# A change to a kernel

A Trainium2 kernel in raw Bass. Each change is traced through the code before it is run; then its result is given, and at the end why.

## The inputs

From the reference program:

~~~python
D_MODEL = 1024
BATCH = 1
SEQ = 512
DEPTH = 2
LRU_WIDTH = D_MODEL
LRU_BLOCKS = 8
LRU_BLOCK_W = LRU_WIDTH // LRU_BLOCKS
CONV_W = 4
LRU_C = 8.0
MLA_HEADS = 8
QK_NOPE = 128
QK_ROPE = 64
QK_HEAD = QK_NOPE + QK_ROPE
V_HEAD = D_MODEL // MLA_HEADS
Q_RANK = 256
KV_RANK = 128
ROPE_THETA = 10000.0
Q_BLOCK = 128
D_FF = -(-8 * D_MODEL // (3 * 256)) * 256
EPS = 1e-6
D_IN = LRU_WIDTH + Q_RANK + KV_RANK + QK_ROPE + 2 * D_MODEL
IN_SPLIT_POINTS = (LRU_WIDTH,
                   LRU_WIDTH + Q_RANK,
                   LRU_WIDTH + Q_RANK + KV_RANK,
                   LRU_WIDTH + Q_RANK + KV_RANK + QK_ROPE,
                   LRU_WIDTH + Q_RANK + KV_RANK + QK_ROPE + D_MODEL)
DEPTH_2 = 1
D_MIX = D_MODEL
MLSTM_WIDTH = D_MIX // 2
MLSTM_HEADS = 4
MLSTM_HEAD_DIM = MLSTM_WIDTH // MLSTM_HEADS
MLSTM_CHUNK = 64
CONV_WIDTH = 4
POOL_WIDTH = D_MIX - MLSTM_WIDTH
POOL_WINDOWS = (2, 4, 8, 16)
POOL_GROUPS = len(POOL_WINDOWS)
N_EXPERTS = 32
TOP_K = 4
def setup_inputs(seed=0):
    out = dict(first_inputs(seed))
    for name, value in second_inputs(seed + 1).items():
        if name != "x":
            out[name + "_2"] = value
    return out
def setup_inputs(seed=0):
    import zlib
    import numpy as np
    out = dict(_drawn_inputs(seed))
    spreads = {}
    factors = {'lru_ba': 8.0,
     'lru_bx': 4.388,
     'q_norm_g': 8.0,
     'kv_norm_g': 5.631,
     'ig_b_2': 64.0,
     'b_gate_2': 8.0,
     'b_up_2': 24.771,
     'b_down_2': 8.0,
     'head_norm_g_2': 2.855}
    for name, (base, spread) in spreads.items():
        noise = np.random.default_rng([zlib.crc32(name.encode()), seed]).standard_normal(out[name].shape)
        drawn = base * np.exp(spread * noise) if base else spread * noise
        out[name] = __import__('jax').numpy.asarray(drawn.astype(out[name].dtype))
    for name, factor in factors.items():
        out[name] = (out[name] * factor).astype(out[name].dtype)
    return out
~~~

## The kernel

This version passes the check below. Parts that the changes do not touch are left out, as marked.

~~~python
from contextlib import ExitStack
import numpy as np
import concourse.bass as bass
from concourse import mybir
F32 = mybir.dt.float32
F32R = mybir.dt.float32r
BF16 = mybir.dt.bfloat16
I32 = mybir.dt.int32
U32 = mybir.dt.uint32
ACT = mybir.ActivationFunctionType
ALU = mybir.AluOpType
AX = mybir.AxisListType
P = 128
D = 1024
S = 512
KD = D // P
NT = S // P
# ... lines 18 to 30 left out
V_BADA, V_CW, V_CB, V_BA, V_BX, V_AP, V_QG, V_KVG = 0, 48, 80, 88, 96, 104, 112, 114
NVEC = 115
K_ID, K_J2, K_ONE = 0, 128, 256
K_INVF, K_SG, K_PH, K_E6, K_E5, K_MOD = 384, 385, 386, 387, 388, 389
K_KEPT = 390
K_MASK, K_TRI, K_LT = 390, 518, 646
# ... lines 37 to 41 left out
SLOT = 2048
class Signals:
    def __init__(self, nc, ctx, names, at, tag=""):
        self.sem = {n: ctx.enter_context(nc.semaphore(n + tag)) for n in names.split()}
        self.count = {n: 0 for n in self.sem}
        self.at, self.known = at, dict(at)
    def inc(self, name, number=None, also=(), n=1):
        self.count[name] += n
        for key in [(name, number), *also]:
            self.at[key] = (name, self.count[name])
        return self.sem[name], n
    def event(self, name, number=None):
        sem, value = self.known[name, number] if self.known else (next(iter(self.sem)), 1)
        return self.sem[sem], value
    def last(self, name):
        return self.sem[name], self.count[name]
FIRST_ADA = 8
OWN_AFTER = [("kv", 0)] + [("ga", i) for i in range(4)] + [("gb", i) for i in range(4)] + [("out", i) for i in range(3)] + [("fi", j) for j in range(1, 5)]
NEXT_AFTER = [("fi", j) for j in range(5, NF)] + [("fo", j) for j in range(KD)] + [("fi", NF + j) for j in range(1, NF)]
def layer_chunks(l):
# ... lines 62 to 69 left out
    ada = {}
    if l == 0:
        ada = {c: ("own", FIRST_ADA + n) for n, c in enumerate(OWN_AFTER)}
# ... lines 73 to 77 left out
W_INDEX = {(k, i): n for n, (k, i, _) in enumerate(W_CHUNKS)}
class Part:
    def __init__(self, sg, l, chunks, prev, used, hi):
        self.sg, self.l, self.chunks, self.prev, self.used, self.hi = sg, l, chunks, prev, used, hi
        self.pieces = [c for c in chunks if c[2]]
        self.position = {c[:2]: n for n, c in enumerate(chunks)}
        self.ada = [c[:2] for c in chunks if not c[2]]
# ... lines 85 to 87 left out
    def raw(self, n):
# ... lines 89 to 100 left out
    kind, i, _ = L.pieces[n]
# ... lines 102 to 107 left out
    kind, i, _ = L.pieces[n]
# ... lines 109 to 116 left out
    for kind, i, _ in W_CHUNKS:
# ... lines 118 to 125 left out
def split3(pe, out, lhi, llo, rhi, rlo, start, stop):
    pe.matmul(out, lhi, rhi, start=start, stop=False)
    pe.matmul(out, lhi, rlo, start=False, stop=False)
    return pe.matmul(out, llo, rhi, start=False, stop=stop)
def column_sums(pe, out, sq, one, first, last):
    for t in range(NT):
        ins = pe.matmul(out[:, t:t + 1], sq[:, t * P:(t + 1) * P], one[:, 0:1], start=first and t == 0, stop=last, skip_group_check=True)
    return ins
def spread(pe, out, cols, ident):
    for t in range(NT):
        ins = pe.matmul(out[:, t * P:(t + 1) * P], cols[:, t:t + 1].broadcast_to([P, P]), ident, start=True, stop=True)
    return ins
def log1p(v, sg, sem, out, u, s, p):
    v.tensor_scalar(s, u, 2.0, None, ALU.add).then_inc(*sg.inc(sem))
    v.wait_ge(*sg.last(sem))
    v.reciprocal(s, s).then_inc(*sg.inc(sem))
# ... lines 142 to 150 left out
        v.wait_ge(*sg.last(sem))
        v.tensor_scalar(out, out, 1.0 / n, None, ALU.add).then_inc(*sg.inc(sem))
        v.wait_ge(*sg.last(sem))
    v.scalar_tensor_tensor(out, out, 2.0, s, ALU.mult, ALU.mult).then_inc(*sg.inc(sem))
# ... lines 155 to 162 stand in the diff
    sp.dma_start(m["vec"][:], W["vecs"][l]).then_inc(*sg.inc("vec_in", n=16))
    by_k = lambda name: W[name][l].rearrange("(k p) n -> p k n", p=P)
    w_in, w_out = by_k("w_in"), by_k("w_out")
    w_fi, w_fo = by_k("w_ffn_in"), by_k("w_ffn_out")
# ... lines 167 to 181 stand in the diff
        raw = m["RAW"][:, slot, :]
        by256 = raw.rearrange("p (k n) -> p k n", k=KD)
        if kind in ("own", "next"):
            w_ada = W["w_ada"][l + (kind == "next")].rearrange("(k p) n -> p k n", p=P)
            sp.dma_start(by256, w_ada[:, :, i * 256:(i + 1) * 256]).then_inc(*sg.inc(f"raw_in{slot}", also=[("raw", n)], n=16))
            continue
        if kind in ("lru", "q", "ga", "gb"):
            c = {"lru": 0, "q": C_Q, "ga": C_GA, "gb": C_GB}[kind] + i * 256
            parts = [(by256, w_in[:, :, c:c + 256])]
        elif kind == "kv":
# ... lines 192 to 194 left out
        elif kind == "uq":
            parts = []
            for k in range(2):
                dst = raw[:, k * 1024:(k + 1) * 1024].rearrange("p (h n) -> p h n", h=4)
# ... lines 199 to 213 left out
        for dst, src in parts:
            sp.dma_start(dst, src).then_inc(*sg.inc(f"raw_in{slot}", also=[("raw", n)], n=16))
# ... lines 216 to 220 left out
SCALE = (NOPE + ROPE) ** -0.5
def layer_act(act, L, after, start, m, b):
    K, X, HH, sg = m["K"], m["X"], m["HH"], L.sg
    fed = [AHEAD if L.prev else 0]
    def feed(upto):
        while fed[0] <= min(upto, len(W_CHUNKS) - 1):
            high(act, m, L, fed[0])
            fed[0] += 1
    def square(t, k):
        if (t, k) >= (1, 2):
# ... lines 231 to 256 stand in the diff
        act.wait_ge(*sg.event("gate_pre", i))
        if i:
            act.wait_ge(*sg.event("lru_done", i - 1))
        act.wait_ge(*sg.event("hb"))
        hb = m["hb"]
        for n in range(2):
            blk = 2 * i + n
            act.activation(m["tr"][:, n, :], b[4 + 2 * n][:], ACT.Tanh, scale=0.5, bias=hb[:, blk:blk + 1])
            ins = act.activation(m["ti"][:, n, :], b[5 + 2 * n][:], ACT.Tanh, scale=0.5, bias=hb[:, 8 + blk:9 + blk])
        ins.then_inc(*sg.inc("act_out", ("lru_tanh", i)))
        act.wait_ge(*sg.event("act_out", ("lru_tanh", i)))
        for n in range(2):
            r = hb[:, 16 + 2 * i + n:17 + 2 * i + n]
            ins = act.activation(m["la"][:, n, :], m["tr"][:, n, :], ACT.Exp, scale=r, bias=r)
# ... lines 271 to 281 left out
    for n, (kind, i, _) in enumerate(W_CHUNKS):
# ... lines 283 to 286 left out
        if kind == "lru":
            for j in range(2):
                act.wait_ge(*sg.event("acc", g + j))
                if i:
                    act.wait_ge(*sg.event("xc", 2 * i + j - 2))
                act.activation(m["xpad"][:, j, 3:3 + S], b[(g + j) % 4][:], ACT.Copy).then_inc(*sg.inc("act_free", g + j, also=[("free", g + j)]))
# ... lines 293 to 333 left out
    for h in range(-2, HEADS):
        if 0 <= h + 1 < HEADS:
            for q in Q_ORDER:
# ... lines 337 to 340 left out
                act.activation(m["P2"][:, (h + 1) % 2, P_AT[q]:P_AT[q] + w], score_bank(b, q), ACT.Exp,
                                       bias=m["nm"][:, n % 8:n % 8 + 1], scale=SCALE,
                                       accum_out=m["sum"][:, n % 8:n % 8 + 1]).then_inc(*sg.inc("act_exp", n))
# ... lines 344 to 392 left out
def layer_dve(v, L, after, start, m, b):
    f = lambda t: t.bitcast(F32)
    K, X, HH, HL, vec, mod, sg = m["K"], m["X"], m["HH"], m["HL"], m["vec"], m["mod"], L.sg
    fed, nw = [AHEAD if L.prev else 0], [AHEAD if L.prev else 0]
    def ada():
        c = fed[0]
        r = L.ada.index(L.chunks[c][:2])
        v.wait_ge(*sg.event("raw", c))
        if r >= 2:
            v.wait_ge(*sg.event("ada_col", r - 2))
        acc, raw = m["acc"][:, r % 2, :], m["RAW"][:, L.raw(c), :]
        v.tensor_scalar(acc, raw[:, 0:256], m["c"][:, 0:1], None, ALU.mult).then_inc(*sg.inc("step_dve"))
        v.wait_ge(*sg.last("step_dve"))
        for k in range(1, KD):
            ins = v.scalar_tensor_tensor(acc, raw[:, k * 256:(k + 1) * 256], m["c"][:, k:k + 1], acc, ALU.mult, ALU.add)
            if k < KD - 1:
                ins.then_inc(*sg.inc("step_dve"))
                v.wait_ge(*sg.last("step_dve"))
        ins.then_inc(*sg.inc("raw_used", c, also=[("ada_acc", r)]))
        fed[0] += 1
    def feed(upto):
        while nw[0] <= min(upto, len(W_CHUNKS) - 1):
            if not L.chunks[fed[0]][2]:
                ada()
                continue
            low(v, m, L, nw[0])
            nw[0] += 1
            fed[0] += 1
    def modulate(bank, lo, hi, *also):
        v.tensor_tensor(mod[:, lo:hi], bank[:, lo:hi], vec[:, V_BADA + lo:V_BADA + hi], ALU.add).then_inc(*sg.inc("step_dve"))
        v.wait_ge(*sg.last("step_dve"))
        for a, e, x, op in ((8, 16, 1.0, ALU.add), (16, 24, 0.5, ALU.mult), (32, 40, 1.0, ALU.add)):
            a, e = max(a, lo), min(e, hi)
            if a < e:
                v.tensor_scalar(mod[:, a:e], mod[:, a:e], x, None, op).then_inc(*sg.inc("step_dve"))
                v.wait_ge(*sg.last("step_dve"))
# ... lines 429 to 461 stand in the diff
    ap = vec[:, V_AP:V_AP + 8]
    v.tensor_scalar(sm[:, 16:24], ap, -1.0, None, ALU.mult).then_inc(*sg.inc("step_dve"))
    v.wait_ge(*sg.last("step_dve"))
    v.tensor_tensor(sm[:, 0:8], ap, sm[:, 16:24], ALU.max).then_inc(*sg.inc("dve_out", "absa", also=[("absa", None)]))
    v.wait_ge(*sg.event("act_out", "expa"))
    log1p(v, sg, "step_dve", sm[:, 24:32], sm[:, 8:16], sm[:, 32:40], sm[:, 40:48])
    v.tensor_scalar(sm[:, 16:24], sm[:, 16:24], 0.0, None, ALU.max).then_inc(*sg.inc("step_dve"))
    v.wait_ge(*sg.last("step_dve"))
    v.tensor_tensor(sm[:, 24:32], sm[:, 24:32], sm[:, 16:24], ALU.add).then_inc(*sg.inc("step_dve"))
    v.wait_ge(*sg.last("step_dve"))
    v.tensor_scalar(hb[:, 16:24], sm[:, 24:32], -LRU_C / 2, None, ALU.mult)
    v.tensor_scalar(hb[:, 24:32], sm[:, 24:32], LRU_C / 2, None, ALU.mult).then_inc(*sg.inc("dve_out", "hb", also=[("hb", None)]))
    def lru_head(i):
        g = FIRST_GROUP["lru", i]
        for j in range(2):
# ... lines 477 to 482 left out
            v.tensor_scalar(xc, pad[:, 0:S], cw(0), vec[:, V_CB + blk:V_CB + blk + 1], ALU.mult, ALU.add).then_inc(*sg.inc("step_dve"))
            v.wait_ge(*sg.last("step_dve"))
            v.scalar_tensor_tensor(xc, pad[:, 1:1 + S], cw(1), xc, ALU.mult, ALU.add).then_inc(*sg.inc("step_dve"))
            v.wait_ge(*sg.last("step_dve"))
            v.scalar_tensor_tensor(xc, pad[:, 2:2 + S], cw(2), xc, ALU.mult, ALU.add).then_inc(*sg.inc("step_dve"))
            v.wait_ge(*sg.last("step_dve"))
            v.scalar_tensor_tensor(xc, pad[:, 3:3 + S], cw(3), xc, ALU.mult, ALU.add).then_inc(*sg.inc("dve_out", ("xc", blk), also=[("xc", blk)]))
    def lru_tail(i):
        tr, ti, la, sq2, rs = m["tr"], m["ti"], m["la"], m["sq2"], m["rs"]
        v.wait_ge(*sg.event("act_out", ("lru_square", i)))
        for n in range(2):
            v.scalar_tensor_tensor(tr[:, n, :], sq2[:, n, :], 1.0, tr[:, n, :], ALU.add, ALU.mult).then_inc(*sg.inc("step_dve"))
            v.wait_ge(*sg.last("step_dve"))
            ins = v.tensor_tensor(tr[:, n, :], tr[:, n, :], rs[:], ALU.max)
        ins.then_inc(*sg.inc("dve_out", ("lru_var", i), also=[("lru_var", i)]))
        v.wait_ge(*sg.event("dve_out", ("xc", 2 * i + 1)))
# ... lines 499 to 505 left out
            v.scalar_tensor_tensor(ti[:, n, :], ti[:, n, :], 0.5, tr[:, n, :], ALU.mult, ALU.mult).then_inc(*sg.inc("step_dve"))
# ... lines 507 to 509 left out
    for n, (kind, i, _) in enumerate(W_CHUNKS):
# ... lines 511 to 595 left out
    def residual(kind, i, count, gain, also=()):
        g = FIRST_GROUP[kind, i]
        for j in range(count):
            k = (i * count + j) % KD
            v.wait_ge(*sg.event("acc", g + j))
# ... lines 601 to 605 left out
    if not L.prev:
        v.wait_ge(*sg.event("ada_col", 11))
        modulate(b[7], 34, 40, ("ada_out", 1))
    norm(1)
    for q in range(2 * NF):
# ... lines 611 to 614 left out
        v.wait_ge(*sg.event("acc", g + 1))
        if q >= 2:
            v.wait_ge(*sg.event("act_hi", ("ff", q - 2)))
# ... lines 618 to 622 left out
        v.wait_ge(*sg.event("act_hi", ("ff", q)))
        v.tensor_tensor(m["hidl"][:, j, :], fh, f(m["hidh"])[:, j, :], ALU.subtract).then_inc(*sg.inc("dve_lo", ("ff", q), also=[("ffl", q)]))
        if j == NF - 1:
            if half == 0 and not L.prev:
                v.wait_ge(*sg.event("ada_col", 15))
                modulate(b[7], 40, 48, ("vec_used", None))
            for jj in range(KD):
                feed(W_INDEX["fo", half * KD + jj] + 2)
                if half:
                    v.wait_ge(*sg.event("dve_free", FIRST_GROUP["fo", jj]))
                if half and jj == KD - 1:
                    for n in range(AHEAD):
# ... lines 635 to 641 stand in the diff
        if g >= 4:
            pe.wait_ge(*sg.event("free", g - 4))
        elif L.prev:
            pe.wait_ge(*L.prev.sg.event("free", GROUPS + g - 4))
        return b[g % 4]
    def weights(n):
        pe.wait_ge(*sg.event("w", n))
        return m["WHI"][:, L.w(n), :], m["WLO"][:, L.w(n), :]
    def stat(t, blocks):
        for k in blocks:
            pe.wait_ge(*sg.event("act_sq", (t, k)))
            ins = column_sums(pe, b[4], m["sq"][:, k % 2, :], one, k == 0, k == KD - 1)
            ins.then_inc(*sg.inc("pe_step", also=[("sq_used", (t, k)), *([("stat", t)] if k == KD - 1 else [])]))
    def root(t):
        pe.wait_ge(*sg.event("rc", t))
        spread(pe, b[4], m["rc"], K[:, K_ID:K_ID + P]).then_inc(*sg.inc("pe_step", also=[("spread", t)]))
    def ada_columns(kind, i):
# ... lines 659 to 661 left out
        which, chunk = L.ada[r]
        if which == "own" and r == 0:
            pe.wait_ge(*sg.event("act_out", ("lru_tanh", 3)))
        pe.wait_ge(*sg.event("ada_acc", r))
        for j in range(2):
# ... lines 667 to 676 stand in the diff
                if norm is not None and j == 0:
                    pe.wait_ge(*sg.event("hl", (norm, k)))
                ins = split3(pe, out[:], hi[:, c:c + P], lo[:, c:c + P], xh[:, k, :], xl[:, k, :], k == 0, k == KD - 1)
            ins.then_inc(*sg.inc("pe_step", also=[("acc", g + j), *([("w_used", n)] if j else [])]))
        ada_columns(kind, i)
    def gates(i):
        pe.wait_ge(*sg.event("lruw_in", 1))
        if i:
            pe.wait_ge(*sg.event("act_out", ("lru_tanh", i - 1)))
        for n in range(2):
            blk = 2 * i + n
            pe.wait_ge(*sg.event("xc", blk))
# ... lines 689 to 700 stand in the diff
    dense("ga", 0)
    pe.wait_ge(*sg.event("act_sq", "qkv"))
    pe.matmul(b[4][:], one, m["sq2"][:, 0, :], start=True, stop=False)
    pe.matmul(b[4][:], one, m["sq2"][:, 1, :], start=False, stop=True)
    pe.matmul(b[5][:], one, m["ti"][:, 0, :], start=True, stop=True).then_inc(*sg.inc("pe_step", also=[("stat", "qkv")]))
    dense("ga", 1)
    pe.wait_ge(*sg.event("ak"))
    pe.matmul(b[6][:], K[:, K_J2:K_J2 + P], m["Ak"][:], start=True, stop=True).then_inc(*sg.inc("pe_step", also=[("kp_acc", None)]))
    for kind, i in (("ga", 2), ("ga", 3), ("gb", 0), ("gb", 1), ("gb", 2), ("gb", 3)):
        dense(kind, i)
    pe.wait_ge(*sg.event("cql"))
    n, g = W_INDEX["ukv", 0], FIRST_GROUP["ukv", 0]
    ukv_hi, ukv_lo = weights(n)
    for j in range(8):
        out = bank(g + j)
        tok, c = slice((j // 2) * P, (j // 2 + 1) * P), 1024 + (j % 2) * 512
        ins = split3(pe, out[:], m["ckvh"][:, tok], m["ckvl"][:, tok], ukv_hi[:, c:c + 512], ukv_lo[:, c:c + 512], True, True)
        ins.then_inc(*sg.inc("pe_step", also=[("acc", g + j)]))
# ... lines 719 to 723 left out
    for h in range(-2, HEADS):
        if 0 <= h + 1 < HEADS:
# ... lines 726 to 728 left out
            for q in Q_ORDER:
# ... lines 730 to 736 left out
                ins.then_inc(*sg.inc("pe_step", also=[("s", 4 * a + q), *([("s", 4 * a)] if q == 2 else [])]))
        if h + 2 < HEADS:
            a = h + 2
            hi, lo = weights(W_INDEX["uq", a // 4])
# ... lines 741 to 756 left out
        if h >= 0:
            for kb in range(4):
# ... lines 759 to 767 left out
                ins.then_inc(*sg.inc("pe_step", also=[("t", (h, kb))]))
# ... lines 769 to 775 left out
            ins.then_inc(*sg.inc("pe_step", also=[("o", h)]))
# ... lines 777 to 783 left out
    for half in range(2):
        for j in range(NF):
            dense("fi", half * NF + j, norm=None if half or j else 1)
        for j in range(KD):
            i = half * KD + j
            n, g = W_INDEX["fo", i], FIRST_GROUP["fo", i]
            hi, lo = weights(n)
            out = bank(g)
            pe.wait_ge(*sg.event("ffl", half * NF + NF - 1))
            for k in range(NF):
                c = k * P
                ins = split3(pe, out[:], hi[:, c:c + P], lo[:, c:c + P], m["hidh"][:, k, :], m["hidl"][:, k, :], k == 0, k == NF - 1)
            ins.then_inc(*sg.inc("pe_step", also=[("acc", g), ("w_used", n)]))
            ada_columns("fo", i)
# ... lines 798 to 899 stand in the diff
    def at(name, kib, shape, dtype=F32):
        m[name] = nc.alloc_sbuf_tensor_at(name, [shape[0], *shape[1:]], dtype, offset=BASE + int(kib * KB))
    at("X", 0, [P, KD, S])
# ... lines 903 to 910 stand in the diff
    at("P2", 112, [P, 2, 1280])
    at("PT", 122, [P, 1280])
    at("x0", 128, [P, NT, D])
# ... lines 914 to 967 left out
def program(nc, W, at):
    with ExitStack() as ctx:
# ... lines 970 to 972 left out
        layers = []
# ... lines 974 to 980 left out
        moe = LoopSignals(nc, ctx, MOE_SIGNALS, at.setdefault("moe", {}))
        final = Signals(nc, ctx, FINAL_SIGNALS, at.setdefault("final", {}))
        W = dict(W, h2tok=nc.dram_tensor("h2_by_token", (S, D), F32).ap(),
                 ybuf=nc.dram_tensor("expert_results", ((MAXB + 1) * BLK, D), F32).ap(),
# ... lines 985 to 998 left out
        def zero_results(pool, first, count):
            with pool.Fori(0, count) as i:
                rows = W["ybuf"][bass.ds((first + i) * BLK, BLK), :].rearrange("t (h n d) -> (t h) n d", h=2, d=P)
                zero = m["zero"][:].rearrange("p (o d) -> p o d", o=1).broadcast_to([P, NT, P])
                pool.dma_start(rows, zero).then_inc(zeroed, 16)
        def phases_of(eng, who, layer_part, moe_part):
            if who != "pool":
                start_program(eng, who, start, m, b, W)
                for l in range(DEPTH):
                    layer_part(eng, layers[l], parts[l + 1])
            else:
                eng.memset(m["zero"][:], 0.0).then_inc(cleared, 1)
                eng.wait_ge(cleared, 1)
                eng.wait_ge(*layers[0].sg.event("kp"))
                zero_results(eng, MIN_BLOCKS + 1, MAXB - MIN_BLOCKS)
            mix_program(eng, who, mixed, m, b, W)
            if who == "pool":
                eng.wait_ge(zeroed, (MAXB - MIN_BLOCKS) * 16)
            route_program(eng, who, route, m, b, W, moe, mix)
            moe_part(eng, blocks(eng, who))
            phase_end(eng, 1)
            final_program(eng, who, final, m, W, moe)
        @block.sync
# ... lines 1022 to 1028 stand in the diff
            gather(sp)
            final_program(sp, "sp", final, m, W, moe)
        @block.scalar
        def _(act):
            phases_of(act, "act", lambda e, L, after: layer_act(e, L, after, start, m, b), lambda e, n: moe_act(e, moe, m, b, W, n))
        @block.vector
        def _(v):
# ... lines 1036 to 1042 stand in the diff
        moe.close()
def constants():
    K = np.zeros((P, NK), np.float32)
    i = np.arange(P)
    K[:, K_ID:K_ID + P] = np.eye(P)
    K[:, K_J2:K_J2 + P] = (i[:, None] % ROPE) == (i[None, :] % ROPE)
    K[:, K_ONE:K_ONE + P] = 1.0
    K[:, K_MASK:K_MASK + P] = np.where(i[None, :] > i[:, None], -1e30, 0.0)
# ... lines 1051 to 1070 left out
    for at, name in ((V2_FIN, "final_norm_g"), (V2_N1, "norm1_g_2"), (V2_CW, "conv_w_2"), (V2_HN, "head_norm_g_2"),
                     (V2_PS, "pool_scale_2"), (V2_N2, "norm2_g_2")):
# ... lines 1073 to 1086 left out
BLK = 64
# ... lines 1088 to 1107 left out
def mix_program(engine, who, L, m, b, W):
    sg = L.sg
    f = lambda t: t.bitcast(F32)
    K, X, HH, HL, vec = m["K"], m["X"], m["HH"], m["HL"], m["vec2"]
# ... lines 1112 to 1114 left out
        sp = engine
        w_in, w_out = [W[n][0].rearrange("(k p) n -> p k n", p=P) for n in ("w_in_2", "w_out_2")]
        for n, (kind, i) in enumerate(MIX_CHUNKS):
# ... lines 1118 to 1149 left out
    if who == "act":
        act = engine
        fed = [AHEAD]
        def feed(upto):
            while fed[0] <= min(upto, CC - 1):
                high(act, m, L, fed[0])
                fed[0] += 1
# ... lines 1157 to 1172 left out
        for n, (kind, i) in enumerate(MIX_CHUNKS):
# ... lines 1174 to 1258 left out
    if who == "dve":
        v = engine
        fed = [AHEAD]
        def feed(upto):
            while fed[0] <= min(upto, CC - 1):
                low(v, m, L, fed[0])
                fed[0] += 1
# ... lines 1266 to 1282 left out
                    v.scalar_tensor_tensor(m["nh"][:, k % 2, :], X[:, k, :], vec[:, V2_N1 + k:V2_N1 + k + 1], b[5][:],
                                           ALU.mult, ALU.mult).then_inc(*sg.inc("mix_out_dve", also=[("h", k)]))
# ... lines 1285 to 1287 left out
                    v.tensor_tensor(HL[:, k - 1, :], m["nh"][:, (k - 1) % 2, :], f(HH)[:, k - 1, :],
                                    ALU.subtract).then_inc(*sg.inc("mix_out_dve", also=[("hl", k - 1)]))
        row = lambda r: m["row"][0:4, r, :]
        for n, (kind, i) in enumerate(MIX_CHUNKS):
# ... lines 1292 to 1441 left out
    if who == "pe":
        pe = engine
        def root(t):
            pe.wait_ge(*sg.event("rc", t))
            spread(pe, b[4 + t], m["rc"], K[:, K_ID:K_ID + P]).then_inc(*sg.inc("mix_pe", also=[("spread", t)]))
# ... lines 1447 to 1466 left out
        def weights(kind, i):
            n = MIX_AT[kind, i]
            pe.wait_ge(*sg.event("w", n))
            return m["WHI"][:, L.w(n), :], m["WLO"][:, L.w(n), :]
        for kind, i in MIX_CHUNKS[:MIX_AT["u", 0]]:
            n, g = MIX_AT[kind, i], MIX_FIRST[kind, i]
            hi, lo = weights(kind, i)
# ... lines 1474 to 1492 left out
        def beside(kind, i):
# ... lines 1494 to 1503 left out
            else:
                hi, lo = weights(kind, i // 2)
# ... lines 1506 to 1553 left out
        def out_part(k, half):
            hi, lo = weights("out", k // 2)
# ... lines 1556 to 1628 left out
MOE_SIGNALS = "mo_gain mo_last mo_first mo_act mo_dve mo_pe mo_down mo_idx mo_x mo_y " + " ".join(f"mo_raw{c}" for c in range(MOE_SLOTS))
# ... lines 1630 to 1638 left out
    def event(self, name, number=None, loop=None, back=0):
        if not self.known:
            return self.sem["mo_pe"], loop + 1
        sem, value = self.known[name, number]
        total = self.total(sem)
        return self.sem[sem], loop * total + (value + total * ((sem in MOE_SEEDED) - back))
def route_program(engine, who, sg, m, b, W, mo, mix):
    K, X, vec = m["K"], m["X"], m["vec2"]
# ... lines 1647 to 1649 left out
        sp = engine
        sp.wait_ge(*mix.event("out", KD - 1))
        for dst, src in ((m["lt"][:], W["consts"][:, K_LT:K_LT + P]), (m["i32"][:], W["consts"][:, K_I32:K_I32 + EXPERTS]),
                         (m["i48"][:], W["consts"][:, K_I48:K_I48 + NB + 1]), (m["i64"][:], W["consts"][:, K_I64:K_I64 + P])):
# ... lines 1654 to 1663 left out
    if who == "act":
# ... lines 1665 to 1679 left out
        for t in range(NT):
            ins = act.activation(m["gates"][:, 4 * t:4 * t + 4], m["mxm"][:, 8 * t:8 * t + 4], ACT.Exp,
                                 bias=m["nmx"][:, t:t + 1], accum_out=m["gs"][:, t:t + 1])
# ... lines 1683 to 1686 left out
        L, mx, mi = m["L"], m["mxm"], m["mi"]
# ... lines 1688 to 1788 left out
            v.tensor_scalar(m["gates"][:, 4 * t:4 * t + 4], m["gates"][:, 4 * t:4 * t + 4], m["gs"][:, t:t + 1], None, ALU.mult)
# ... lines 1790 to 1915 left out
def moe_pe(pe, sg, m, b, count):
# ... lines 1917 to 1919 left out
    def bias(out, sel, w):
# ... lines 1921 to 1976 left out
        ins = products(c, b[2], m["hT"])
# ... lines 1978 to 1987 left out
def final_program(engine, who, sg, m, W, mo):
# ... lines 1989 to 1998 left out
    if who == "dve":
        v = engine
        def norm(t):
            v.wait_ge(*sg.event("root", t))
            v.reciprocal(m["fs"][:, t:t + 1], m["fs"][:, t:t + 1]).then_inc(*sg.inc("fi_step"))
            v.wait_ge(*sg.last("fi_step"))
            v.scalar_tensor_tensor(m["ot"][:, t, :], m["x2t"][:, t, :], m["fs"][:, t:t + 1], m["gf"][:], ALU.mult, ALU.mult).then_inc(*sg.inc("fi_dve", ("done", t), also=[("done", t)]))
# ... lines 2006 to 2065 left out
def kernel(**inputs):
# ... lines 2067 to 2073 left out
    at = {}
    for _ in range(2):
        nc = _bacc.Bacc("TRN2", target_bir_lowering=False, num_devices=1)
        W = {n: nc.dram_tensor(n, a.shape, mybir.dt.from_np(a.dtype), kind="ExternalInput").ap() for n, a in arrays.items()}
        W["out"] = nc.dram_tensor("out", (1, S, D), F32, kind="ExternalOutput").ap()
# ... lines 2079 to 2081 left out
~~~

## The check

Each version is built for the chip and then run in the instruction-level simulator with its race detector on. The run must end, and the outputs must be finite and agree with the reference within bounds. A version can fail by a data race, a semaphore race, a deadlock, NaN or inf, wrong values, a read of memory that it has not written, or a refusal by the build. The simulator fills memory that was never written with NaN and refuses most reads of bytes that still belong to an earlier tile.

## Change 1, to the kernel above

~~~diff
--- before.py
+++ after.py
@@ -155,8 +155,9 @@
     v.wait_ge(*sg.last(sem))
 LAYER_SIGNALS = """step_act step_dve raw_in0 raw_in1 raw_in2 raw_in3 vec_in lruw_in raw_used w_hi pe_step
     act_free dve_free act_out dve_out act_sq act_root act_hi dve_h dve_lo act_exp act_pt act_qk
-    dve_max dve_p dve_qa dve_pt dve_y ada_out"""
-def layer_loads(sp, L, start, m, W):
+    pair_in0 pair_in1 pair_in2 pair_in3 dve_max dve_p dve_qa dve_pt dve_y ada_out"""
+PAIRS_BEFORE = {0: (0,), 2: (1, 2, 3)}
+def layer_loads(sp, L, m, W):
     sg, l = L.sg, L.l
     if L.prev:
         sp.wait_ge(*L.prev.sg.event("vec_used"))
@@ -167,15 +168,26 @@
     w_uq = W["w_uq"][l].rearrange("(k p) h d -> p k h d", p=P)
     w_ukv = W["w_ukv"][l]
     h = ROPE // 2
+    def pair(p):
+        w_ada = W["w_ada"][0].rearrange("(k p) n -> p k n", p=P)
+        if p >= 2:
+            sp.wait_ge(*sg.event("rows", p - 2))
+        for c in range(2):
+            i = p + 4 * c
+            sp.dma_start(m["pairs"][:, 2 * (p % 2) + c, :].rearrange("p (k n) -> p k n", k=KD),
+                         w_ada[:, :, i * 256:(i + 1) * 256]).then_inc(*sg.inc(f"pair_in{p}", also=[("pair", p)], n=16))
     for n, (kind, i, _) in enumerate(L.chunks):
         slot = L.raw(n)
+        if not L.prev and n in PAIRS_BEFORE:
+            for p in PAIRS_BEFORE[n]:
+                pair(p)
         for e in L.raw_free(n):
             sp.wait_ge(*e)
         if n == 4:
             if L.prev:
                 sp.wait_ge(*L.prev.sg.event("acc", FIRST_GROUP["fo", 2 * KD - 1]))
             else:
-                sp.wait_ge(*start.event("ada_done"))
+                sp.wait_ge(*sg.event("rows", 3))
             for j, name in enumerate(("lru_wa", "lru_wx")):
                 sp.dma_start(m["lruw"][:, 8 * j:8 * j + 8, :],
                              W[name][l].rearrange("g i j -> i g j")).then_inc(*sg.inc("lruw_in", j, n=16))
@@ -231,26 +243,36 @@
             act.wait_ge(*sg.event("sq_used", (t, k - 2) if k >= 2 else (t - 1, KD - 2 + k)))
         act.activation(m["sq"][:, k % 2, :], X[:, k, :], ACT.Square).then_inc(*sg.inc("act_sq", (t, k)))
     def norm(t, eps):
-        if t:
-            act.wait_ge(*sg.event("stat", t))
-        elif L.prev:
-            act.wait_ge(*L.prev.sg.event("stat", 2))
-        else:
-            act.wait_ge(*start.event("st_stat", KD - 1))
-        out, sums = (m["rc"], b[4][:, 0:NT]) if t or L.prev else (m["rstd"], b[4][:])
-        act.activation(out[:], sums, ACT.Sqrt, bias=K[:, eps:eps + 1], scale=1.0 / D).then_inc(*sg.inc("act_root", t))
+        act.wait_ge(*(sg.event("stat", t) if t else L.prev.sg.event("stat", 2)))
+        act.activation(m["rc"][:], b[4][:, 0:NT], ACT.Sqrt, bias=K[:, eps:eps + 1], scale=1.0 / D).then_inc(*sg.inc("act_root", t))
         scale, shift = (8, 0) if t == 0 else (32, 24)
         act.wait_ge(*sg.event("ada_out", t))
         for k in range(KD):
-            if t == 0 and not L.prev and k in (0, 4):
-                feed(k // 4)
             act.wait_ge(*sg.event("dve_h", ("n", t, k)))
             if k >= 2:
                 act.wait_ge(*sg.event("hl", (t, k - 2)))
             h = dict(scale=m["mod"][:, scale + k:scale + k + 1], bias=m["mod"][:, shift + k:shift + k + 1])
             act.activation(m["nh"][:, k % 2, :], m["nt"][:, k % 2, :], ACT.Identity, **h)
             act.activation(HH[:, k, :], m["nt"][:, k % 2, :], ACT.Identity, **h).then_inc(*sg.inc("act_hi", ("h", t, k)))
-    norm(0, K_E6)
+    def opening():
+        for k in range(KD):
+            if k % 2 == 0:
+                act.wait_ge(*sg.event("pair_out", k // 2))
+            act.wait_ge(*sg.event("dve_h", ("n", 0, k)))
+            if k >= 2:
+                act.wait_ge(*sg.event("hl", (0, k - 2)))
+            h = dict(scale=m["mod"][:, 8 + k:9 + k], bias=m["mod"][:, k:k + 1])
+            source = m["nts"][:, k, :]
+            act.activation(m["nh"][:, k % 2, :], source, ACT.Identity, **h)
+            act.activation(HH[:, k, :], source, ACT.Identity, **h).then_inc(*sg.inc("act_hi", ("h", 0, k)))
+            if k == 1:
+                feed(1)
+        act.wait_ge(*start.event("st_ang"))
+        act.activation(m["T"][:], m["ang"][:], ACT.Sin)
+    if L.prev:
+        norm(0, K_E6)
+    else:
+        opening()
     act.wait_ge(*sg.event("absa"))
     act.activation(m["sm"][:, 8:16], m["sm"][:, 0:8], ACT.Exp, scale=-1.0).then_inc(*sg.inc("act_out", "expa"))
     def lru_tail(i):
@@ -429,33 +451,52 @@
         v.nop().then_inc(*sg.inc("ada_out", lo, also=also))
     def norm(t):
         v.wait_ge(*sg.event("act_root", t))
-        if t or L.prev:
-            root = b[4]
-            v.reciprocal(m["rc"][:], m["rc"][:]).then_inc(*sg.inc("dve_out", ("rc", t), also=[("rc", t)]))
-            v.wait_ge(*sg.event("spread", t))
-        else:
-            root = m["rstd"]
-            v.reciprocal(root[:], root[:]).then_inc(*sg.inc("step_dve"))
-            v.wait_ge(*sg.last("step_dve"))
+        root = b[4]
+        v.reciprocal(m["rc"][:], m["rc"][:]).then_inc(*sg.inc("dve_out", ("rc", t), also=[("rc", t)]))
+        v.wait_ge(*sg.event("spread", t))
         for k in range(KD + 1):
             if k < KD:
                 if k >= 2:
                     v.wait_ge(*sg.event("act_hi", ("h", t, k - 2)))
                 v.tensor_tensor(m["nt"][:, k % 2, :], X[:, k, :], root[:], ALU.mult).then_inc(*sg.inc("dve_h", ("n", t, k)))
-            if t == 0 and not L.prev and k in (1, 5):
-                feed(k // 4)
             if k:
                 v.wait_ge(*sg.event("act_hi", ("h", t, k - 1)))
                 v.tensor_tensor(HL[:, k - 1, :], m["nh"][:, (k - 1) % 2, :], f(HH)[:, k - 1, :],
                                 ALU.subtract).then_inc(*sg.inc("dve_lo", ("h", t, k - 1), also=[("hl", (t, k - 1))]))
+    def opening():
+        v.wait_ge(*start.event("st_root"))
+        v.reciprocal(m["rc"][:], m["rc"][:]).then_inc(*sg.inc("dve_out", ("rc", 0), also=[("rc", 0)]))
+        v.wait_ge(*sg.event("spread", 0))
+        def scaled(p):
+            for k in (2 * p, 2 * p + 1):
+                v.tensor_tensor(m["nts"][:, k, :], X[:, k, :], b[4][:], ALU.mult).then_inc(*sg.inc("dve_h", ("n", 0, k)))
+        def rest(p):
+            for k in (2 * p, 2 * p + 1):
+                v.wait_ge(*sg.event("act_hi", ("h", 0, k)))
+                v.tensor_tensor(HL[:, k, :], m["nh"][:, k % 2, :], f(HH)[:, k, :], ALU.subtract).then_inc(*sg.inc("dve_lo", ("h", 0, k), also=[("hl", (0, k))]))
+        scaled(0)
+        for p in range(4):
+            c = 2 * p
+            v.wait_ge(*sg.event("rows", p))
+            if p >= 2:
+                v.wait_ge(*sg.event("pair_col", p - 2))
+            v.tensor_copy(m["acc"][:, p % 2, :], b[5 if p % 2 else 7][:, 0:256]).then_inc(*sg.inc("dve_out", ("rows_sb", p), also=[("rows_sb", p)]))
+            v.wait_ge(*sg.event("pair_col", p))
+            v.tensor_tensor(mod[:, c:c + 2], b[6][:, c:c + 2], vec[:, V_BADA + c:V_BADA + c + 2], ALU.add)
+            v.scalar_tensor_tensor(mod[:, 8 + c:10 + c], b[6][:, 8 + c:10 + c], 1.0, vec[:, V_BADA + 8 + c:V_BADA + 10 + c],
+                                   ALU.add, ALU.add).then_inc(*sg.inc("ada_out", ("p", p), also=[("pair_out", p)]))
+            if p < 3:
+                scaled(p + 1)
+            if p == 0:
+                feed(1)
+            rest(p)
     v.wait_ge(*sg.event("vec_in"))
     if L.prev:
         v.wait_ge(*L.prev.sg.event("ada_col", len(L.prev.ada) - 1))
         modulate(b[6], 0, 48, ("ada_out", 0), ("ada_out", 1))
+        norm(0)
     else:
-        v.wait_ge(*start.event("ada_done"))
-        modulate(b[6], 0, 16, ("ada_out", 0))
-    norm(0)
+        opening()
     sm, hb = m["sm"], m["hb"]
     v.tensor_scalar(hb[:, 0:16], vec[:, V_BA:V_BA + 16], 0.5, None, ALU.mult).then_inc(*sg.inc("step_dve"))
     v.wait_ge(*sg.last("step_dve"))
@@ -635,7 +676,7 @@
                         low(v, m, after, n)
                 residual("fo", half * KD + jj, 1, 40)
     v.wait_ge(*sg.event("dve_free", FIRST_GROUP["fo", 2 * KD - 1]))
-def layer_pe(pe, L, m, b):
+def layer_pe(pe, L, start, m, b):
     K, HH, HL, sg = m["K"], m["HH"], m["HL"], L.sg
     one = K[:, K_ONE:K_ONE + P]
     def bank(g):
@@ -667,10 +708,12 @@
             c = 2 * chunk + j
             ins = pe.matmul(b[7 if which == "own" else 6][:, c:c + 1], m["acc"][:, r % 2, j * P:(j + 1) * P], one[:, 0:1], start=True, stop=True)
         ins.then_inc(*sg.inc("pe_step", also=[("ada_col", r)]))
-    def dense(kind, i, xh=HH, xl=HL, norm=None):
+    def dense(kind, i, xh=HH, xl=HL, norm=None, between=None):
         n, g = W_INDEX[kind, i], FIRST_GROUP[kind, i]
         hi, lo = weights(n)
         for j in range(2):
+            if j and between:
+                between()
             out = bank(g + j)
             for k in range(KD):
                 c = k * 256 + j * P
@@ -689,12 +732,59 @@
             for g in range(2):
                 ins = pe.matmul(b[4 + 2 * n + g][:], m["lruw"][:, 8 * g + blk, :], m["xc"][:, blk % 4, :], start=True, stop=True)
         ins.then_inc(*sg.inc("pe_step", also=[("gate_pre", i)]))
+    def rows(p):
+        pe.wait_ge(*sg.event("pair", p))
+        pe.wait_ge(*start.event("st_ev", 5 if p % 2 else 7))
+        if p >= 2:
+            pe.wait_ge(*sg.event("rows_sb", p - 2))
+        out = b[5 if p % 2 else 7]
+        for k in range(KD):
+            for c in range(2):
+                q = 32 * (2 * c + k % 2)
+                ins = pe.matmul(out[q:q + 32, 0:256], m["c"][:, k:k + 1].broadcast_to([P, 32]),
+                                m["pairs"][:, 2 * (p % 2) + c, k * 256:(k + 1) * 256], start=k < 2, stop=k >= KD - 2)
+        ins.then_inc(*sg.inc("pe_step", also=[("rows", p)]))
+    def turned(p):
+        pe.wait_ge(*sg.event("rows_sb", p))
+        for j in range(2):
+            for e in range(2):
+                ins = pe.matmul(b[6][:, 2 * p + j:2 * p + j + 9:8], m["acc"][:, p % 2, j * P:(j + 1) * P],
+                                K[:, K_ID + 32 * e:K_ID + 32 * e + 65:64], start=e == 0, stop=e == 1)
+        ins.then_inc(*sg.inc("pe_step", also=[("pair_col", p)]))
+    def first_products(p):
+        for g in range(4):
+            hi, lo = weights(g // 2)
+            if p == 0:
+                pe.wait_ge(*start.event("st_ev" if g % 2 else "st_eva", g))
+            for k in (2 * p, 2 * p + 1):
+                if g == 0:
+                    pe.wait_ge(*sg.event("hl", (0, k)))
+                c = k * 256 + (g % 2) * P
+                ins = split3(pe, b[g][:], hi[:, c:c + P], lo[:, c:c + P], HH[:, k, :], HL[:, k, :], k == 0, k == KD - 1)
+            if p == 3:
+                ins.then_inc(*sg.inc("pe_step", also=[("acc", g), *([("w_used", g // 2)] if g % 2 else [])]))
     if L.prev:
         root(0)
-    for i in range(4):
-        dense("lru", i, norm=None if i else 0)
-        if i:
-            gates(i - 1)
+        for i in range(4):
+            dense("lru", i, norm=None if i else 0)
+            if i:
+                gates(i - 1)
+    else:
+        pe.wait_ge(*start.event("st_eva", 4))
+        root(0)
+        pe.wait_ge(*start.event("st_c"))
+        pe.wait_ge(*start.event("st_eva", 6))
+        rows(0)
+        turned(0)
+        for p in range(4):
+            if p < 3:
+                rows(p + 1)
+                turned(p + 1)
+            first_products(p)
+        dense("lru", 2, between=lambda: gates(0))
+        gates(1)
+        dense("lru", 3)
+        gates(2)
     dense("q", 0)
     gates(3)
     dense("kv", 0)
@@ -798,102 +888,69 @@
             if half and j >= 2:
                 stat(2, (j - 2,))
     stat(2, (KD - 2, KD - 1))
-ADA_DVE = [i for i in range(FIRST_ADA) if i % 3]
-START_SIGNALS = "st_sq st_stat st_x st_k st_c st_pos st_dve st_xt st_ev st_sin st_eva st_ada " + " ".join(f"st_w{i}" for i in range(FIRST_ADA))
+START_SIGNALS = "st_x0 st_x1 st_x2 st_x3 st_k st_mask st_c st_pos st_dve st_xt st_ev st_eva st_sq st_root st_ang"
 def start_program(engine, who, sg, m, b, W):
     K = m["K"]
     if who == "sp":
-        engine.dma_start(K[:], W["consts"][:, 0:K_KEPT]).then_inc(*sg.inc("st_k", n=16))
-        engine.dma_start(m["mask0"][:], W["consts"][:, K_MASK:K_MASK + P]).then_inc(*sg.inc("st_k", n=16))
-        engine.dma_start(m["x0"][:], W["x"][0].rearrange("(t p) d -> p t d", p=P)).then_inc(*sg.inc("st_x", n=16))
-        engine.dma_start(m["c"][:], W["c_cols"]).then_inc(*sg.inc("st_c", n=16))
-        engine.dma_start(m["posi"][:], W["positions"].broadcast_to([P, S])).then_inc(*sg.inc("st_pos", n=16))
-        w_ada = W["w_ada"][0].rearrange("(k p) n -> p k n", p=P)
-        for i in range(FIRST_ADA):
-            engine.dma_start(m[f"ada{i // 4}"][:, i % 4, :].rearrange("p (k n) -> p k n", k=KD),
-                             w_ada[:, :, i * 256:(i + 1) * 256]).then_inc(*sg.inc(f"st_w{i}", also=[("ada_in", i)], n=16))
+        sp = engine
+        sp.dma_start(K[:], W["consts"][:, 0:K_KEPT]).then_inc(*sg.inc("st_k", n=16))
+        sp.dma_start(m["posi"][:], W["positions"].broadcast_to([P, S])).then_inc(*sg.inc("st_pos", n=16))
+        for t in range(NT):
+            sp.dma_start(m["x0"][:, t, :], W["x"][0, t * P:(t + 1) * P, :]).then_inc(*sg.inc(f"st_x{t}", n=16))
+        sp.dma_start(m["c"][:], W["c_cols"]).then_inc(*sg.inc("st_c", n=16))
+        sp.dma_start(m["mask0"][:], W["consts"][:, K_MASK:K_MASK + P]).then_inc(*sg.inc("st_mask", n=16))
     if who == "dve":
         v = engine
         pf, a, k, T = m["posf"][:], m["ang"][:], m["rot"][:], m["T"][:]
         v.memset(m["xpad"][:, :, 0:3], 0.0)
-        engine.wait_ge(*sg.event("st_k"))
+        v.wait_ge(*sg.event("st_k"))
         v.tensor_copy(m["idb"][:], K[:, K_ID:K_ID + P])
-        v.tensor_copy(m["maskb"][:], m["mask0"][:])
-        engine.wait_ge(*sg.event("st_pos"))
+        v.wait_ge(*sg.event("st_pos"))
         v.tensor_copy(pf, m["posi"][:]).then_inc(*sg.inc("st_dve"))
-        engine.wait_ge(*sg.last("st_dve"))
+        v.wait_ge(*sg.last("st_dve"))
         v.tensor_scalar(m["rs"][:], pf, 0.0, None, ALU.is_equal)
         v.tensor_scalar(a, pf, K[:, K_INVF:K_INVF + 1], None, ALU.mult).then_inc(*sg.inc("st_dve"))
-        engine.wait_ge(*sg.last("st_dve"))
+        v.wait_ge(*sg.last("st_dve"))
         v.tensor_scalar(k, a, 1.0 / (2 * np.pi), None, ALU.mult).then_inc(*sg.inc("st_dve"))
-        engine.wait_ge(*sg.last("st_dve"))
+        v.wait_ge(*sg.last("st_dve"))
         v.tensor_scalar(k, k, 12582912.0, -12582912.0, ALU.add, ALU.add).then_inc(*sg.inc("st_dve"))
-        engine.wait_ge(*sg.last("st_dve"))
+        v.wait_ge(*sg.last("st_dve"))
         for part in TWO_PI:
             v.scalar_tensor_tensor(a, k, -part, a, ALU.mult, ALU.add).then_inc(*sg.inc("st_dve"))
-            engine.wait_ge(*sg.last("st_dve"))
+            v.wait_ge(*sg.last("st_dve"))
         v.tensor_scalar(a, a, K[:, K_SG:K_SG + 1], K[:, K_PH:K_PH + 1], ALU.mult, ALU.add).then_inc(*sg.inc("st_dve"))
-        engine.wait_ge(*sg.last("st_dve"))
+        v.wait_ge(*sg.last("st_dve"))
         v.tensor_scalar(k, a, float(np.pi), -2 * float(np.pi), ALU.is_gt, ALU.mult).then_inc(*sg.inc("st_dve"))
-        engine.wait_ge(*sg.last("st_dve"))
+        v.wait_ge(*sg.last("st_dve"))
         v.tensor_tensor(a, a, k, ALU.add).then_inc(*sg.inc("st_dve"))
-        engine.wait_ge(*sg.last("st_dve"))
-        v.tensor_scalar(a, a, 3.1415925, -3.1415925, ALU.min, ALU.max).then_inc(*sg.inc("st_dve", "ang"))
-        for t in range(0, 8):
-            engine.wait_ge(*sg.event("st_xt", t))
-            dst = m["X"][:, t, :]
-            if t % 2:
-                v.tensor_copy(dst, b[t][:]).then_inc(*sg.inc("st_ev", t))
-        for n, i in enumerate(ADA_DVE):
-            acc, raw = m["acc"][:, n % 2, :], m[f"ada{i // 4}"][:, i % 4, :]
-            engine.wait_ge(*sg.event("ada_in", i))
-            if n >= 2:
-                engine.wait_ge(*sg.event("ada_col", ADA_DVE[n - 2]))
-            engine.tensor_scalar(acc, raw[:, 0:256], m["c"][:, 0:1], None, ALU.mult).then_inc(*sg.inc("st_dve"))
-            for k in range(1, KD):
-                engine.wait_ge(*sg.last("st_dve"))
-                engine.scalar_tensor_tensor(acc, raw[:, k * 256:(k + 1) * 256], m["c"][:, k:k + 1], acc,
-                                            ALU.mult, ALU.add).then_inc(*sg.inc("st_dve", also=[("ada_used", i)]))
+        v.wait_ge(*sg.last("st_dve"))
+        v.tensor_scalar(a, a, 3.1415925, -3.1415925, ALU.min, ALU.max).then_inc(*sg.inc("st_ang"))
+        for t in range(1, 8, 2):
+            v.wait_ge(*sg.event("st_xt", t))
+            v.tensor_copy(m["X"][:, t, :], b[t][:]).then_inc(*sg.inc("st_ev", t))
+        v.wait_ge(*sg.event("st_mask"))
+        v.tensor_copy(m["maskb"][:], m["mask0"][:])
     if who == "act":
-        engine.wait_ge(*sg.event("st_dve", "ang"))
-        engine.activation(m["T"][:], m["ang"][:], ACT.Sin).then_inc(*sg.inc("st_sin"))
-        for t in range(0, 8, 2):
-            engine.wait_ge(*sg.event("st_xt", t))
-            engine.activation(m["X"][:, t, :], b[t][:], ACT.Copy).then_inc(*sg.inc("st_eva", t))
-        for k in range(KD):
-            engine.wait_ge(*sg.event("st_ev" if k % 2 else "st_eva", k))
-            if k >= 2:
-                engine.wait_ge(*sg.event("st_stat", k - 2))
-            engine.activation(m["sq"][:, k % 2, :], m["X"][:, k, :], ACT.Square).then_inc(*sg.inc("st_sq", k))
+        act = engine
+        act.wait_ge(*sg.event("st_k"))
+        act.activation(m["warm"][:], K[:, K_ONE:K_ONE + 1], ACT.Sqrt)
+        for t in range(NT):
+            act.wait_ge(*sg.event(f"st_x{t}"))
+            act.activation(m["sq"][:].rearrange("p a n -> p (a n)"), m["x0"][:, t, :], ACT.Square, accum_out=m["rc"][:, t:t + 1]).then_inc(*sg.inc("st_sq"))
+            act.wait_ge(*sg.last("st_sq"))
+        act.activation(m["rc"][:], m["rc"][:], ACT.Sqrt, bias=K[:, K_E6:K_E6 + 1], scale=1.0 / D).then_inc(*sg.inc("st_root"))
+        for t in (4, 0, 2, 6):
+            act.wait_ge(*sg.event("st_xt", t))
+            act.activation(m["X"][:, t, :], b[t][:], ACT.Copy).then_inc(*sg.inc("st_eva", t))
     if who == "pe":
-        engine.wait_ge(*sg.event("st_k"))
-        engine.wait_ge(*sg.event("st_x"))
-        for k in range(KD):
-            for t in range(NT):
-                ins = engine.transpose(b[k][:, t * P:(t + 1) * P], m["x0"][:, t, k * P:(k + 1) * P], K[:, K_ID:K_ID + P])
-            ins.then_inc(*sg.inc("st_xt", k))
-        engine.wait_ge(*sg.event("st_c"))
-        engine.wait_ge(*sg.event("st_eva", 6))
-        for k in range(KD):
-            engine.wait_ge(*sg.event("st_sq", k))
-            engine.matmul(b[4][:], K[:, K_ONE:K_ONE + P], m["sq"][:, k % 2, :], start=(k == 0), stop=(k == KD - 1)).then_inc(*sg.inc("st_stat", k))
-        for i in range(FIRST_ADA + 2):
-            if i - 2 in ADA_DVE:
-                engine.wait_ge(*sg.event("ada_used", i - 2))
-                for j in range(2):
-                    c = 2 * (i - 2) + j
-                    ins = engine.matmul(b[6][:, c:c + 1], m["acc"][:, ADA_DVE.index(i - 2) % 2, j * P:(j + 1) * P],
-                                        K[:, K_ONE:K_ONE + 1], start=True, stop=True)
-                ins.then_inc(*sg.inc("st_ada", also=[("ada_col", i - 2), ("ada_done", None)]))
-            if i >= FIRST_ADA or i in ADA_DVE:
-                continue
-            engine.wait_ge(*sg.event("ada_in", i))
-            for j in range(2):
-                for k in range(KD):
-                    c = k * 256 + j * P
-                    ins = engine.matmul(b[6][:, 2 * i + j:2 * i + j + 1], m[f"ada{i // 4}"][:, i % 4, c:c + P], m["c"][:, k:k + 1],
-                                        start=(k == 0), stop=(k == KD - 1))
-            ins.then_inc(*sg.inc("st_ada", also=[("ada_used", i), ("ada_done", None)]))
+        pe = engine
+        pe.wait_ge(*sg.event("st_k"))
+        for t in range(NT):
+            pe.wait_ge(*sg.event(f"st_x{t}"))
+            for k in (4, 1, 0, 3, 2, 5, 6, 7):
+                ins = pe.transpose(b[k][:, t * P:(t + 1) * P], m["x0"][:, t, k * P:(k + 1) * P], K[:, K_ID:K_ID + P])
+                if t == NT - 1:
+                    ins.then_inc(*sg.inc("st_xt", k))
 TWO_PI = (6.28125, 0.0019350051879882812, 3.019915981956753e-07)
 def tensors(nc, ctx):
     m = {}
@@ -903,8 +960,8 @@
     at("RAW", 16, [P, RAW_SLOTS, SLOT])
     at("WHI", 48, [P, W_SLOTS, SLOT], F32R)
     at("WLO", 72, [P, W_SLOTS, SLOT], F32R)
-    at("ada0", 96, [P, 4, SLOT])
-    at("ada1", 144, [P, 4, SLOT])
+    at("pairs", 144, [P, 4, SLOT])
+    at("nts", 112, [P, KD, S])
     at("HH", 96, [P, KD, S], F32R)
     at("HL", 112, [P, KD, S], F32R)
     at("V", 96, [P, NT, D])
@@ -1022,7 +1079,7 @@
         def _(sp):
             start_program(sp, "sp", start, m, b, W)
             for l in range(DEPTH):
-                layer_loads(sp, layers[l], start, m, W)
+                layer_loads(sp, layers[l], m, W)
             mix_program(sp, "sp", mixed, m, b, W)
             route_program(sp, "sp", route, m, b, W, moe, mix)
             moe_sp(sp, moe, m, W, blocks(sp, "sp"))
@@ -1036,7 +1093,7 @@
             phases_of(v, "dve", lambda e, L, after: layer_dve(e, L, after, start, m, b), lambda e, n: moe_dve(e, moe, m, b, n))
         @block.tensor
         def _(pe):
-            phases_of(pe, "pe", lambda e, L, after: layer_pe(e, L, m, b), lambda e, n: moe_pe(e, moe, m, b, n))
+            phases_of(pe, "pe", lambda e, L, after: layer_pe(e, L, start, m, b), lambda e, n: moe_pe(e, moe, m, b, n))
         @block.gpsimd
         def _(pool):
             phases_of(pool, "pool", None, lambda e, n: moe_pool(e, moe, m, W, n))
~~~

### Trace

1. Inventory, in diff order.
- `LAYER_SIGNALS`: adds `pair_in0..3`. `layer_loads` loses `start` and gains `pair(p)`, two DMAs into `pairs`. The wait before `lruw` becomes `rows` 3.
- `layer_act`: layer 0 gets `opening()`, reading `nts` and writing `nh` and `HH`. Sin moves to its end.
- `layer_dve`: `opening()` uses `rc`, b[4], `nts`, `acc`, b[5]/b[7], b[6], `mod`, `HL`.
- `layer_pe`: adds `rows`, `turned`, `first_products`, and `between` in `dense`.
- `start_program`: x arrives in four DMAs; the square sums move to ACT; the evacuation order changes.
- `tensors`: `pairs` at 144, `nts` at 112; `ada0`, `ada1` go.
- `layer_pe` now receives `start`.

2. Loads. Chunk 0 is preceded by pair 0, chunk 2 by pairs 1, 2, 3. `pair(2)` waits `rows` 0 and reuses slots 0,1; `pair(3)` waits `rows` 1 and reuses slots 2,3. Each pair semaphore reaches 32 after two DMAs, and `("pair", p)` keeps the last value, 32. Could this stall? PE needs pair 1 for `rows(1)`, and pair 1 is issued before the wait inside `pair(2)`. `first_products(0)` needs chunks 0 and 1, both issued before chunk 2's pairs. No cycle here.

3. Addresses. `pairs` is 4 x 8 KiB, 144 to 176, exactly old `ada1`. `nts` is 8 x 2 KiB, 112 to 128, the same bytes as `HL`. Does `HL[:, k]` destroy an unread `nts[:, k]`? `rest(p)` waits `act_hi` ("h",0,k), raised by the second ACT read of `nts[:, k]`. The other indices are disjoint, so the alias is ordered. `lruw` waits `rows` 3, the last read of `pairs`.

4. `rows(p)` values. q = 32*(2c + k%2): k=0 writes partitions 0 and 64, k=1 writes 32 and 96, k=2 returns to 0 and 64. `start=k < 2` opens each quadrant once, and k=6,7 close them. The Trainium skill's PSUM page makes the cleared region bank x quadrant, so the four sums are independent. The 32-column output starts are legal column-tile positions.

5. `turned(p)`. For p=1, j=0 the output is columns 2 and 10. e=0 selects rows 0 and 64, e=1 rows 32 and 96, so even and odd k add up. `mod` columns 2,3 take the shift and 10,11 the scale plus 1. For p=3, j=1 the columns are 7 and 15. Indices are right.

6. Bank sharing. `rows(0)` writes b[7] after `st_ev` 7, `rows(1)` writes b[5] after `st_ev` 5, and `rows(2)` waits `rows_sb` 0. `turned(p+1)` waits `rows_sb` p+1, which DVE issues after reading b[6] for pair p; DVE is a strict FIFO. b[6] is first written after `st_eva` 6. `acc` is rewritten for p=2 after `pair_col` 0. Each hand-over has its wait.

7. DVE/ACT/PE progress. ACT k=0,1 need `pair_out` 0, then `feed(1)`. DVE does `scaled(1)`, `feed(1)`, `rest(0)`. ACT k=2 needs `hl` (0,0), produced in `rest(0)`. PE `first_products(0)` needs `hl` 0,1 and chunks 0,1, then issues `rows(2)`. The last trip, p=3, raises `acc` 0..3 and `w_used` 0,1. In `dense("lru", 2)`, j=0 needs `free` 0; `gates(0)` needs `xc` 0,1 and `lruw_in`. None of these needs group 5. No deadlock appears.

8. Square sums. `x0[:, t, :]` holds 128 tokens by 1024, and `sq` viewed flat is 1024 wide. `accum_out` puts the token sums in `rc[:, t]`, and Sqrt with 1/D follows a wait. DVE takes the reciprocal after `st_root`, and PE `spread` runs after `rc` 0. Values fit.

9. Who writes `X` before `scaled(0)` reads it? Old norm(0) waited `act_root` 0, which came after all eight squares and hence after every `st_eva`. That chain is removed. Now ACT runs `for t in (4, 0, 2, 6)`: X[4] raises `st_eva` to 1, X[0] to 2, X[2] to 3, X[6] to 4. DVE copies X[1], X[3], X[5], X[7] itself.

10. DVE's waits before `scaled(0)` are: `st_xt` (PE transposes), `st_mask`, `vec_in`, `start.event("st_root")`, `sg.event("spread", 0)`. `st_root` is raised before ACT's first copy. `spread` 0 comes from PE after `pe.wait_ge(*start.event("st_eva", 4))`, value 1, and `rc` 0. Value 1 covers X[4] only. PE waits `st_eva` 6 after `root(0)`, so `spread` 0 does not carry it.

11. Does any other line order X[0]? `scaled(0)` runs `v.tensor_tensor(m["nts"][:, 0, :], X[:, 0, :], b[4][:], ...)` immediately after that wait. The `rows` 0 wait, which does carry `st_eva` 6, stands after `scaled(0)`. ACT's `activation(m["X"][:, 0, :], b[0][:], ACT.Copy)` therefore has no path to the DVE read. ACT's FIFO orders X[0] after X[4], the wrong direction for help. X[1] is DVE's own and waited earlier through `st_ev` consumers or not, but the cross-engine X[0] pair stays open regardless.

12. X[2] in `scaled(1)` and X[4], X[6] later follow DVE's wait on `rows` 0, which PE raises after `st_eva` 6. Those are covered; only index 0 is exposed.

13. X[1] correction: DVE's write of X[1] is followed by its copies of X[3], X[5] and X[7], by the `maskb` copy and by the reciprocal that raises `rc` 0; DVE then waits `spread` 0, which PE raises after waiting `rc` 0. That is a semaphore round trip behind the write, so X[1] is ordered.

14. Remaining places. `c` is read by PE after `st_c`; later DVE readers follow `rows`. `T` is written at the end of ACT's opening, before its `xpad` copies. Sin reads `ang` after `feed(1)`; the addresses of `ang` and the definition of `warm` are in left-out lines and are not judged.

15. Weighing. The one found fault is the unordered ACT write and DVE read of `X[:, 0, :]`, present on every schedule as a missing edge even where timing would hide it. It comes early, before the first modulated block. The race detector is expected to report it as a data race.

Verdict before the run: it fails with a data race (chance of passing: 8 in 100).

### Result

The version failed with a data race.

~~~text
RaceCondition: Single-core race (core 0)
READ(X_49) without proper synchronization with prior op WRITE(X_49) which is Activation instruction #8, but this READ is only synchronized with Activation instructions through #7.
Prior Instruction I-990 : ACT Activation wait:S[st_xt]>=3 out=[dt.float32@X_49_set:[[4096, 128], [1, 512]]] in=[dt.float32@bank0_set:[[512, 128], [1, 512]], 0, 1, 0] func=ActivationFunctionType.Copy  update:S[st_eva]++1
Current Instruction I-2976 : DVE TensorTensor wait:S[pe_step_0]>=1 out=[dt.float32@nts_54_set:[[4096, 128], [1, 512]]] in=[dt.float32@X_49_set:[[4096, 128], [1, 512]], dt.float32@bank4_set:[[512, 128], [1, 512]]] op=AluOpType.mult  update:S[dve_h_0]++1
~~~

## Trying a fix

Step 11 found this. `I-990` is ACT's copy into `X[:, 0, :]`, instruction #8; `I-2976` is the multiply in `scaled(0)`, covered through #7, the `X[4]` copy that `spread` 0 carries. The repair must bring `st_eva` 0 to DVE before `scaled(0)`.

~~~diff
--- before.py
+++ after.py
@@ -475,4 +475,5 @@
                 v.wait_ge(*sg.event("act_hi", ("h", 0, k)))
                 v.tensor_tensor(HL[:, k, :], m["nh"][:, k % 2, :], f(HH)[:, k, :], ALU.subtract).then_inc(*sg.inc("dve_lo", ("h", 0, k), also=[("hl", (0, k))]))
+        v.wait_ge(*start.event("st_eva", 0))
         scaled(0)
         for p in range(4):
~~~

`st_eva` 0 is the value 2, so DVE reads `X[0]` only after ACT's second copy. That copy depends on PE's transposes alone, so no cycle arises, and the increments for `X[2]` and `X[6]` follow the counted ones on ACT. Later reads of `X` keep the `rows` 0 edge. The main risk is a second fault that this early stop hid, perhaps over the delayed Sin or a buffer placed in left-out lines. Chance of passing: 77 in 100.

The patched version passed the check.

The pass confirms the cause and the absence of a further fault under this check; the patched version was not run on a chip. The wait cures the fault, and it keeps the change whole. It gives up the overlap of the first multiply with the copy that it reads. The forecast's "depends on PE's transposes alone" is false: in ACT's order that copy also follows the Squares, which wait for `st_x0` to `st_x3`, the Sqrt and the copy of `X[4]`.

## Why change 1 failed

A count vouches for the copies up to it and for nothing later, so a reader on another engine that relies on this count needs, directly or through a chain of waits, a count at least that of the copy that it reads. The Trainium skill's overview gives the ground: engines are ordered through semaphores, and unsynchronised access to the same memory is a real hazard. The chain of step 9 protected this read before the change. A chip could read `X[0]` before it is written; how often was not measured.

The trace in hindsight. The trace's forecast was right. Steps 9 to 11 decided it.
- Step 6, "`b[6]` is first written after `st_eva` 6": the start transposes write `b[6]` earlier; what comes after that wait is `turned`'s first column write and every later write of `b[6]`.
- Step 10 gives "DVE's waits before `scaled(0)` are:" an incomplete list. It omits `st_k`, `st_pos` and the `st_dve` waits; none carries the copy of `X[0]`.
- Step 11 leaves X[1] at "or not"; step 13 settles it.

Step 12's "only index 0 is exposed" recounts correctly. Step 14 left `ang` and `warm` open on left-out lines. The patched version's pass answers the doubts on deadlock, aliasing and values in the simulator, and nothing about the chip.

To carry over. When a change reorders copies that share one counting semaphore, or replaces a late wait by an earlier one, list the count after each copy, and check that the count that reaches each reader on another engine, directly or through other engines, is at least the count of the copy it reads.
